# A change to a kernel

A Trainium2 kernel in raw Bass. Each change is traced through the code before it is run; then its result is given, and at the end why.

## The inputs

From the reference program:

~~~python
D_MODEL = 1024
BATCH = 1
SEQ = 512
DEPTH = 1
GRID_W = 64
CTX_LEN = 256
EPS = 1e-6
NA_HEADS = 8
HEAD_DIM = 64
NA_WIDTH = NA_HEADS * HEAD_DIM
NA_ROWS = 8
NA_COLS = 16
ROPE_THETA = 10000.0
SSD_HEADS = 8
SSD_HEAD_DIM = 64
SSD_WIDTH = SSD_HEADS * SSD_HEAD_DIM
SSD_GROUPS = 2
SSD_STATE = 128
SSD_CONV = 3
SSD_CHUNK = 128
GN = SSD_GROUPS * SSD_STATE
XBC_WIDTH = SSD_WIDTH + 2 * GN
MIX_WIDTH = NA_WIDTH + SSD_WIDTH
IN_WIDTH = 3 * NA_WIDTH + SSD_WIDTH + XBC_WIDTH + 2 * SSD_HEADS
D_FF = 2816
FFN_CONV = 3
N_MIXERS = 2
ATT_Q_HEADS = 16
ATT_KV_HEADS = 4
ATT_GROUP = ATT_Q_HEADS // ATT_KV_HEADS
ATT_HEAD_DIM = 64
WINDOW = 128
ATT_BLOCK = 128
REL_BUCKETS = 32
REL_MAX_DIST = 128
RET_HEADS = 4
RET_QK_DIM = D_MODEL // RET_HEADS
RET_V_DIM = 2 * RET_QK_DIM
RET_CHUNK = 128
ROPE_BASE = 10000.0
FFN_HIDDEN = -(-8 * D_MODEL // (3 * 256)) * 256
_drawn_inputs = setup_inputs
def setup_inputs(seed=0):
    out = dict(first_inputs(seed))
    for name, value in second_inputs(seed + 1).items():
        if name != "x":
            out[name + "_2"] = value
    return out
def setup_inputs(seed=0):
    import zlib
    import numpy as np
    out = dict(_drawn_inputs(seed))
    spreads = {}
    factors = {'ctx': 17.372,
     'rpb': 7.085,
     'ssd_conv_b': 8.0,
     'ssd_d': 8.0,
     'ffn_conv_b': 8.0,
     'att_sink_2': 8.0,
     'mix_norm_pre_2': 4.493,
     'mix_norm_post_2': 3.291,
     'ffn_norm_pre_2': 3.019,
     'ffn_norm_post_2': 4.415,
     'c_ctx': 5.075}
    for name, (base, spread) in spreads.items():
        noise = np.random.default_rng([zlib.crc32(name.encode()), seed]).standard_normal(out[name].shape)
        drawn = base * np.exp(spread * noise) if base else spread * noise
        out[name] = __import__('jax').numpy.asarray(drawn.astype(out[name].dtype))
    for name, factor in factors.items():
        out[name] = (out[name] * factor).astype(out[name].dtype)
    return out
~~~

## The kernel

This version passes the check below. Parts that the changes do not touch are left out, as marked.

~~~python
from contextlib import ExitStack
import concourse.bass as bass
import numpy as np
from concourse import mybir
ALU = mybir.AluOpType
ACT = mybir.ActivationFunctionType
F32 = mybir.dt.float32
F32R = mybir.dt.float32r
AX_X = mybir.AxisListType.X
P = 128
D = 1024
DC = D // P
S = 512
CTX = 256
# ... lines 15 to 21 left out
QH = 16
BUCKETS, MAX_DIST, WINDOW = 32, 128, 128
NEG = -1e30
BLK = 2048
# ... lines 26 to 51 left out
A_KT, A_KCT, A_X, A_XST, A_BT, A_CT, A_COS, A_SIN, A_TMP = 10752, 12800, 13824, 17920, 19968, 20992, 22016, 22528, 23040
# ... lines 53 to 73 left out
def build(nc, T):
    es = ExitStack()
    with es:
# ... lines 77 to 80 left out
        ps = [es.enter_context(nc.psum_tensor(f"bank{i}", [P, 512], F32)) for i in range(8)]
# ... lines 82 to 137 left out
        half_used = sem("half_used")
        tile_free = sem("tile_free")
# ... lines 140 to 167 left out
        brow_dram = nc.dram_tensor("bias_rows", (16, 512), F32, kind="Internal").ap()
        copies_dram = nc.dram_tensor("bias_copies", (16, P, 512), F32, kind="Internal").ap()
        block = es.enter_context(nc.Block())
        row_slot = [ada[:, 0:BLK], ada[:, BLK:], A(A_ACC1, BLK), A(A_ACC1 + BLK, BLK)]
        X, XR, HC = A(A_X, DC, S), A(A_XR, DC, S), A(A_HCTX, DC, CTX)
        row1, row2 = A(A_ROW1, 1024), A(A_ROW2, 1024)
        HID = A(A_HID, FC, S)
        q1, kT, kcT, vcT = A(A_QT, 4, S), A(A_KT, 4, S), A(A_KCT, 4, CTX), A(A_VCT, 4, CTX)
# ... lines 176 to 178 left out
        cosT, sinT, tmp = A(A_COS, S), A(A_SIN, S), A(A_TMP, 4, 512)
# ... lines 180 to 195 left out
        def load_ada(eng, src, c, off=0):
            eng.wait_ge(ada_used, c - 1 + off)
            s = c % 2
            eng.dma_start(ada[:, s * BLK:(s + 1) * BLK], src).then_inc(ada_in[s], 16)
        def load_block(sp, b, off=0):
            if b >= 2 or not isinstance(off, int):
                sp.wait_ge(lo_done, (b - 1) + off)
            src = T["w"][bass.ds(b + off, 1)].rearrange("a p n -> p (a n)")
            sp.dma_start(w_raw[b % 2][:], src).then_inc(raw_in[b % 2], 16)
# ... lines 205 to 217 left out
        def chunk_products(b, ft, bank, k, first=0, final=DC - 1):
            hi, lo = (w[b % 2][:, :].rearrange("p (f k n) -> p f k n", f=2, k=DC) for w in (w_hi, w_lo))
            for m, (w, x) in enumerate(((hi, h_hi), (hi, h_lo), (lo, h_hi))):
                last = nc.tensor.matmul(bank[:, :], w[:, ft, k, :], x[:, k, :], start=k == first and m == 0, stop=k == final and m == 2)
            return last
        def products(pe, b, ft, bank, off=0):
            if ft == 0:
                pe.wait_ge(lo_done, b + 1 + off)
            for k in range(DC):
                last = chunk_products(b, ft, bank, k)
# ... lines 228 to 243 left out
        def down_products(pe, b, off, gslot, bank_free=None):
# ... lines 245 to 260 left out
            pe.wait_ge(tile_free, bank_free)
# ... lines 262 to 288 left out
        def squares(act, r, c, src, buf, n=S, scale=1.0):
# ... lines 290 to 292 left out
            nc.scalar.activation(buf[:, k % 2, 0:n], src, ACT.Square, scale=scale).then_inc(sq_done, 1)
        def add_squares(dve, r, c, buf, n=S):
# ... lines 295 to 300 left out
            s = buf[:, 2, 0:n] if r != 1 else tmp[:, 3, 0:n]
            if c == 0:
                nc.vector.tensor_copy(s, buf[:, k % 2, 0:n]).then_inc(sq_used, 1)
            else:
                nc.vector.tensor_tensor(s, s, buf[:, k % 2, 0:n], ALU.add).then_inc(sq_used, 1)
        def mean(pe, r, buf, bank, n=S):
            pe.wait_ge(sq_used, 8 * r + 8)
            s = buf[:, 2, 0:n] if r != 1 else tmp[:, 3, 0:n]
            for t in range(n // P):
                last = nc.tensor.matmul(ps[bank][:, t:t + 1], s[:, t * P:(t + 1) * P], con_("mean")[:, 0:1], start=True, stop=True)
            last.then_inc(mean_done, 1)
        def mean_head(pe, r, buf, bank):
            pe.wait_ge(sq_used, 8 * r + 7)
            for t in range(4):
                nc.tensor.matmul(ps[bank][:, t:t + 1], buf[:, 2, t * P:(t + 1) * P], con_("mean")[:, 0:1], start=t == 0, stop=False)
        def mean_last(pe, r, buf, bank):
            pe.wait_ge(sq_done, 8 * r + 8)
            for t in range(4):
                last = nc.tensor.matmul(ps[bank][:, t:t + 1], buf[:, 1, t * P:(t + 1) * P], con_("mean")[:, 0:1], start=False, stop=t == 3)
# ... lines 320 to 324 left out
        def root(act, r, bank, n=S, eps="eps"):
            act.wait_ge(mean_done, r + 1)
            nc.scalar.activation(rcol[r], ps[bank][:, 0:n // P], ACT.Sqrt, bias=con_(eps)).then_inc(root_done, 1)
# ... lines 328 to 330 left out
        def spread(pe, r, bank, n=S, of=None):
# ... lines 332 to 334 left out
            for t in range(n // P):
                last = nc.tensor.matmul(ps[bank][:, t * P:(t + 1) * P], col[:, t:t + 1].to_broadcast([P, P]), ident, start=True, stop=True)
            return last
        def affine(act, m, gain, shift, xn, hb, aside=None, turned=None):
            for c in range(DC):
                k = 8 * m + c
                act.wait_ge(xn_done, k + 1)
                src = turned(c) if turned else xn[:, c % 2, :] if m else X[:, c, :]
                if c == 0 and m in (1, 2):
                    nc.scalar.activation(h_hi[:, c, :], src, ACT.Identity, bias=shift(c), scale=gain(c)).then_inc(aff_done, 1)
                    continue
                nc.scalar.activation(h_hi[:, c, :], src, ACT.Identity, bias=shift(c), scale=gain(c))
                if k >= 2:
                    act.wait_ge(h_low, k - 1)
                nc.scalar.activation(hb[:, c % 2, :], src, ACT.Identity, bias=shift(c),
                                     scale=gain(c)).then_inc(aff_done, 1)
                if c == 2 and aside:
                    aside()
        def normalise(dve, link, m, src, xn, hb, bank, gain, shift, aside=None):
            for c in range(DC + 1):
                if c < DC:
# ... lines 356 to 358 left out
                    nc.vector.tensor_tensor(xn[:, c % 2, :], src[:, c, :], ps[bank][:, :], ALU.mult).then_inc(xn_done, 1)
                if c == 0:
                    dve.wait_ge(xn_done, 8 * m + 1)
                    link(nc.vector.tensor_scalar(hb[:, 0, :], xn[:, 0, :], gain, shift, ALU.mult, ALU.add))
# ... lines 363 to 392 left out
        for c in range(0, 6, 2):
            src = [(bT, k * 128) if k < 4 else (bcT, (k - 4) * 128) for k in (c, c + 1)]
            TR.append(([v[:, f, at:at + 128] for v, at in src for f in range(2)],
# ... lines 396 to 399 left out
        NG = 16
        SCORE1, TURN1, WEIGH1 = (4, 5, 6, 0), (1, 2), (7, 3)
        prob1, pt1 = [A(at, 512) for at in A_PROB], [A(at, 4, 256) for at in A_PT]
        def attention1_pe(pe, turns):
            s = at1
            def scores(G):
# ... lines 406 to 408 left out
                if t == 0:
                    pe.wait_ge(tile_free, 21 + j)
                for part in range(2):
                    for odd in range(2):
                        rows, bank = slice(64 * odd, 64 * odd + 64), ps[SCORE1[(2 * G + odd) % 4]]
                        keys = kcT[rows, j, :] if part else tokens(kT[rows, j, :], KEY_COL[t], 32)
                        last = nc.tensor.matmul(bank[:, 256 * part:256 * part + 256], q1[rows, j, t * 128:(t + 1) * 128], keys,
# ... lines 416 to 418 left out
            def turn(G, odd):
# ... lines 420 to 423 left out
                else:
                    pe.wait_ge(tile_free, 22 + u)
# ... lines 426 to 429 left out
            def weigh(G):
# ... lines 431 to 434 left out
                elif G == 1:
                    pe.wait_ge(tile_free, 24)
# ... lines 437 to 455 left out
        def attention1_act(act, turns):
            s = at1
            def exp(G, odd):
# ... lines 459 to 462 left out
                nc.scalar.activation(prob1[u % 4], ps[SCORE1[u % 4]][:, :], ACT.Exp, scale=-1.0, bias=neg_max[:, u % 16:u % 16 + 1],
                                     accum_out=row_sum[:, u % 16:u % 16 + 1]).then_inc(s["probs"], 1)
            def copy(G, odd):
                u = 2 * G + odd
                act.wait_ge(s["ptr"], u + 1)
                if u == 0:
                    act.wait_ge(tile_free, 24)
                if G >= 2:
                    act.wait_ge(s["pv"], G - 1)
                nc.scalar.activation(pt1[G % 2][:, :, 128 * odd:128 * odd + 128],
                                     ps[TURN1[u % 2]][:, :].rearrange("p (k q) -> p k q", k=4), ACT.Copy).then_inc(s["pt"], 1)
            def out_high(G):
                act.wait_ge(s["pv"], G + 1)
                hi, lo, src = out1(G)
                nc.scalar.activation(hi, src, ACT.Copy).then_inc(s["ohi"], 1)
            for G in turns:
                if G == 2:
                    copy(0, 0)
                    copy(0, 1)
                if G < NG:
                    exp(G, 0)
                    exp(G, 1)
                if 2 <= G <= NG:
                    copy(G - 1, 0)
                    copy(G - 1, 1)
                if G >= 2:
                    out_high(G - 2)
        def attention1_dve(dve, turns):
            s = at1
            def top(G, odd):
                j, t, u = G // 4, G % 4, 2 * G + odd
                local = ps[SCORE1[u % 4]][:, 0:256].rearrange("p (r c) -> p r c", r=ROWS)
                col = slice(u % 16, u % 16 + 1)
                dve.wait_ge(s["scores"], u + 1)
                nc.vector.tensor_reduce(ctx_top[:, col], ps[SCORE1[u % 4]][:, 256:512], AX_X, ALU.min).then_inc(s["top"], 1)
                dve.wait_ge(s["top"], u + 1)
                nc.vector.tensor_tensor_reduce(out=local, in0=local, in1=bias_w[VARIANT[t]][:, :, 2 * j + odd, :], scale=-1.0,
                                               scalar=ctx_top[:, col], op0=ALU.add, op1=ALU.min,
                                               accum_out=neg_max[:, col]).then_inc(s["nmax"], 1)
            def inverse(G):
                two = slice(2 * G % 16, 2 * G % 16 + 2)
                dve.wait_ge(s["probs"], 2 * G + 2)
                nc.vector.reciprocal(row_inv[:, two], row_sum[:, two]).then_inc(s["rinv"], 1)
            def out_low(G):
                dve.wait_ge(s["ohi"], G + 1)
                hi, lo, src = out1(G)
                nc.vector.tensor_tensor(lo, src, hi, ALU.subtract).then_inc(s["olo"], 1)
            for G in turns:
                if G < NG:
                    top(G, 0)
# ... lines 513 to 519 stand in the diff
                    if q == 0:
                        dve.wait_ge(hi_done, B_OUT + 2)
                    if q == 3:
                        dve.wait_ge(lo_done, B_OUT + 1)
                    part = slice(q * 512, q * 512 + 512)
                    last = nc.vector.tensor_tensor(w_lo[1][:, part], w_raw[1][:, part], w_hi[1][:, part], ALU.subtract)
                    if q == 3:
                        last.then_inc(lo_done, 1)
                if G >= 4:
                    out_low(G - 4)
                if G in (NG + 1, NG + 2):
                    d = G - NG - 1
                    nc.vector.tensor_tensor(rows_of[:, d], row_parts[:, 128 * d:128 * d + 128].unsqueeze(1).to_broadcast([P, 8, 128]),
                                            con_("rowhead").unsqueeze(2).to_broadcast([P, 8, 128]), ALU.mult).then_inc(sd["rows"], 1)
        def attention1_pool(pool):
            s = at1
            for u in range(2 * NG):
                pool.wait_ge(s["rinv"], u // 2 + 1)
                nc.gpsimd.tensor_scalar(prob1[u % 4], prob1[u % 4], row_inv[:, u % 16:u % 16 + 1], 1.0,
                                        ALU.mult, ALU.mult).then_inc(s["norm"], 1)
                if u in (9, 13, 17, 21):
                    q = (u - 9) // 4
                    if q == 0:
                        pool.wait_ge(hi_done, B_OUT + 1)
                        pool.wait_ge(half_used, 2 * (B_OUT - 1))
                    part = slice(q * 512, q * 512 + 512)
                    last = nc.gpsimd.tensor_tensor(w_lo[0][:, part], w_raw[0][:, part], w_hi[0][:, part], ALU.subtract)
                    if q == 3:
                        last.then_inc(lo_done, 1)
        NG = 16
        q2, k2 = view(over, A2_Q - A_OVER, QH, 512), view4(over, A2_K - A_OVER, 4, 2, 512)
        b2 = view4(arena, A2_BIAS, 2, 4, 384)
        prob2, pt2 = A(A2_PROB, 8, 384), view4(arena, A2_PT, 2, 3, 512)
        vt2, vtok2 = view(ada, 0, 2, 512), view4(ada, 1024, 4, 4, 64)
        SCORE2, O_AHEAD = (4, 5, 6), ((2, 0), (2, 1), (3, 0))
        def span2(G):
            g, t = G // 4, G % 4
            lo, hi = max(t - 1, 0), min(t + 1, 3) + 1
            return g, t, lo, hi
        def place2(hq):
            return 256 * (hq % 2) + 128 * (hq // 2)
        def out2(G, h):
            g, t = G // 4, G % 4
            return h[:, 2 * g:2 * g + 2, t * 128:(t + 1) * 128]
        def attention2_pe(pe, ahead):
# ... lines 565 to 574 left out
            def turn(G, hq):
                g, t, lo, hi = span2(G)
                pe.wait_ge(s["norm"], 4 * G + hq + 1)
                if G == 0:
                    pe.wait_ge(tile_free, F_QKV + 9 + hq)
# ... lines 580 to 605 left out
            for G in range(1, NG + 2):
                if G == 4:
                    pe.wait_ge(tile_free, F_UP2)
# ... lines 609 to 628 left out
        def attention2_act(act, ahead):
            s = at2
            def exp(G, hq):
# ... lines 632 to 637 left out
                nc.scalar.activation(prob2[:, u % 8, 0:w], ps[SCORE2[u % 3]][:, 0:w], ACT.Exp, scale=-1.0, bias=neg_max[:, u % 16:u % 16 + 1],
# ... lines 639 to 686 left out
        def attention2_dve(dve, link, ahead):
            s = at2
            if ahead == 1:
                link(nc.vector.tensor_scalar(neg_sink, par_("sink"), -1.0, None, ALU.mult))
            def top(G, hq):
# ... lines 692 to 697 left out
                nc.vector.tensor_tensor_reduce(out=ps[SCORE2[u % 3]][:, 0:w], in0=ps[SCORE2[u % 3]][:, 0:w], in1=b2[:, g % 2, hq, off:off + w], scale=-1.0,
                                               scalar=neg_sink[:, h:h + 1], op0=ALU.add, op1=ALU.min,
                                               accum_out=neg_max[:, u % 16:u % 16 + 1]).then_inc(s["nmax"], 1)
            def sink_input(G, pair):
                two, h = pair_of(G, pair), 4 * (G // 4) + 2 * pair
                dve.wait_ge(s["nmax"], 4 * G + 2 * pair + 2)
                nc.vector.tensor_tensor(sink_in[:, two], neg_max[:, two], par_("sink")[:, h:h + 2], ALU.add).then_inc(s["sinkin"], 1)
            def inverse(G, pair):
                two = pair_of(G, pair)
                dve.wait_ge(s["sinke"], 2 * G + pair + 1)
                link(nc.vector.tensor_tensor(row_sum[:, two], row_sum[:, two], sink_e[:, two], ALU.add))
                nc.vector.reciprocal(row_inv[:, two], row_sum[:, two]).then_inc(s["rinv"], 1)
# ... lines 710 to 727 left out
            if ahead == 2:
                inverse(0, 0)
# ... lines 730 to 732 left out
                inverse(0, 1)
# ... lines 734 to 736 left out
            for G in range(1, NG + 2):
                if 2 <= G < NG:
                    top(G, 0)
                if 2 <= G <= NG:
                    inverse(G - 1, 1)
# ... lines 742 to 748 left out
                if G < NG:
                    inverse(G, 0)
# ... lines 751 to 792 left out
        def ssd_pool():
# ... lines 794 to 801 left out
            for n in range(8):
# ... lines 803 to 809 left out
                if d == 1:
                    pool.wait_ge(sd["t"], 2 * c + 2)
                    nc.gpsimd.tensor_tensor(carry[2 * c], carry[2 * c], carry[2 * c + 1], ALU.add).then_inc(sd["both"], 1)
# ... lines 813 to 903 left out
        def ssd_act(act):
            nc.scalar.activation(row_sel, con_("rowchunk").unsqueeze(2).to_broadcast([P, 4, 128]), ACT.Copy).then_inc(sd["rows"], 1)
            for n in range(1, 9):
# ... lines 907 to 909 left out
                for half in range(2):
                    m = 2 * n - 2 + half
                    act.wait_ge(sd["bc"], m + 1)
                    for h in range(4):
                        at = c * 8 + 4 * half + h
                        last = nc.scalar.activation(decay[(n - 1) % 4][:, 4 * half + h, :], ps[1 + m % 3][:, h * 128:(h + 1) * 128], ACT.Relu,
                                                    scale=-1.0, bias=cscol[:, d, at:at + 1])
                    last.then_inc(sd["dmin"], 1)
                act.wait_ge(sd["dmin"], 2 * n)
                nc.scalar.activation(decay[(n - 1) % 4], decay[(n - 1) % 4], ACT.Exp, scale=-1.0).then_inc(sd["dexp"], 1)
# ... lines 920 to 934 left out
        def ssd_dve(dve, link):
            for n in range(10):
                d, k, c = n % 2, n // 2, ORDER[n % 2][n // 2]
                new = state0[:, d, :] if k == 0 else hin[:, 4 * d + AFTER[d][k], :]
                if k:
# ... lines 940 to 942 left out
                    link(nc.vector.tensor_tensor(heads(new), heads(old), dec, ALU.mult))
                dve.wait_ge(sd["st"], n + 1)
                if k:
                    nc.vector.tensor_tensor(new, new, ps[5 + d][:, :], ALU.add).then_inc(sd["stf"], 1)
# ... lines 947 to 969 left out
            def y_out(c):
                dve.wait_ge(sd["y"], c + 1)
                for f in range(4):
                    dst = xsT[:, f, c * 128:(c + 1) * 128]
                    last = nc.vector.scalar_tensor_tensor(out=dst, in0=dst, scalar=par_("d")[:, f:f + 1],
                                                          in1=ps[5 + c % 2][:, f * 128:(f + 1) * 128], op0=ALU.mult, op1=ALU.add)
# ... lines 976 to 1002 left out
        def _(sp):
# ... lines 1004 to 1039 left out
            src = bass.AP(tensor=brow_dram.tensor, offset=0, ap=[[512, QH], [0, P], [1, 512]])
            sp.wait_ge(brow_out, 16)
            sp.dma_start(copies_dram, src).then_inc(copies_out, 16)
# ... lines 1043 to 1063 left out
            def load_bias2(g):
                src = bass.AP(tensor=copies_dram.tensor, offset=4 * g * 512 * P + P - 1, ap=[[511, P], [512 * P, 4], [1, 384]])
                sp.dma_start(b2[:, g % 2], src).then_inc(bias2_in[g % 2], 16)
# ... lines 1067 to 1088 left out
        def _(pool):
# ... lines 1090 to 1103 left out
            def plain_sum(f):
# ... lines 1105 to 1107 left out
                else:
                    pool.wait_ge(sqf_used, f)
                    nc.gpsimd.tensor_tensor(SQF[:, 2, :], SQF[:, 2, :], SQF[:, f % 2, :], ALU.add).then_inc(sqf_used, 1)
# ... lines 1111 to 1127 left out
            def left_sums(q0):
                for t in range(4):
                    pool.wait_ge(o_scaled, 2 * (q0 + t) + 1)
                    nc.gpsimd.tensor_tensor(XRT[:, t, 0:512], XRT[:, t, 0:512], turn_sum[:, t % 2, 0:512], ALU.add).then_inc(add_left, 1)
# ... lines 1132 to 1138 left out
        def _(pe):
# ... lines 1140 to 1171 left out
            def w_in_tile(n, off=0, ctx=True):
                pe.wait_ge(tile_free, n - 3 + off)
# ... lines 1174 to 1198 left out
            def turn_group(k):
                if k >= 2:
                    pe.wait_ge(tr_out, k - 1)
                if k == 0:
                    pe.wait_ge(tile_free, 8)
# ... lines 1204 to 1210 left out
                for m, src in enumerate(TR[k][0]):
                    last = nc.tensor.transpose(ps[6 + k % 2][:, m * 128:(m + 1) * 128], src, ident)
# ... lines 1213 to 1250 left out
            pe.wait_ge(tile_free, 20)
# ... lines 1252 to 1259 left out
            def tiles(b0, f0, turns):
                with pe.Fori(0, turns) as i:
                    for n in range(4):
                        pe.wait_ge(tile_free, f0 + n - 3 + 4 * i)
                        products(pe, b0 + n // 2, n % 2, ps[n], 2 * i)
            def last_turn(b, f):
                for n in (0, 1):
                    pe.wait_ge(tile_free, f + n - 3)
                    products(pe, b, n, ps[n])
                pe.wait_ge(tile_free, f)
# ... lines 1270 to 1327 left out
            pe.wait_ge(tile_free, F_UP)
# ... lines 1329 to 1341 left out
            def one_tile(b0, f0, n):
                pe.wait_ge(tile_free, f0 + n - 3)
# ... lines 1344 to 1367 left out
            pe.wait_ge(tile_free, F_QKV + 4)
# ... lines 1369 to 1375 left out
            pe.wait_ge(tile_free, F_QKV + 6)
# ... lines 1377 to 1429 left out
            def down_rows(b0, g0, bank_free):
# ... lines 1431 to 1433 left out
                for ts in ((2, 3), (0, 1)):
                    if ts[0] == 0:
                        pe.wait_ge(tile_free, bank_free)
# ... lines 1437 to 1465 left out
        def _(act):
# ... lines 1467 to 1492 left out
            for c in range(DC):
                nc.scalar.activation(hc_hi[:, c, :], HC[:, c, :], ACT.Identity, bias=mod1[:, c, 1:2], scale=gain1[:, c, 1:2]).then_inc(hctx_high, 1)
                act.wait_ge(hctx_high, 2 * c + 1)
                nc.scalar.activation(HC[:, c, :], HC[:, c, :], ACT.Identity, bias=mod1[:, c, 1:2],
                                     scale=gain1[:, c, 1:2]).then_inc(hctx_high, 1)
            taps = 0
            for n, (kind, j) in enumerate(KINDS):
                if n == 5:
                    load_ada(act, T["ada1"][10], 10)
                if 5 <= n < 15:
                    c = 2 * n + 1 if n < 9 else n + 9
                    load_ada(act, T["ada1"][c], c)
                if n == 8:
                    act.wait_ge(brow_out, 16)
                if kind in ("xs", "b", "c"):
                    m = {"xs": 0, "b": 4, "c": 6}[kind] + j
                    todo = [({"xs": xsT, "b": bT, "c": cT}[kind], ps[n % 4][:, :], tmp[:, 2, :], half_used, tile_free)]
                    if n < N_CTX:
                        todo.append(({"xs": xscT, "b": bcT}[kind], ps[4 + n % 2][:, 0:CTX], tmp[:, 3, 0:CTX], ctx_done, ctx_free))
                    for dst, src, buf, made, summed in todo:
                        act.wait_ge(made, n + 1)
                        if taps:
                            act.wait_ge(tap_silu, taps)
                        taps += 1
                        nc.scalar.activation(buf, src, ACT.Identity, bias=conv[:, 3, m:m + 1],
                                             scale=conv[:, 1, m:m + 1]).then_inc(tap_done, 1)
                        act.wait_ge(summed, n + 1)
                        nc.scalar.activation(dst[:, j, :], buf, ACT.Silu).then_inc(tap_silu, 1)
                if kind == "v":
                    act.wait_ge(half_used, n + 1)
                    act.wait_ge(tile_free, n)
                    for t in range(4):
                        last = nc.scalar.activation(v_win[t][:, j, :].rearrange("p (r c) -> p r c", r=ROWS),
                                                    tokens(ps[n % 4][:, :], KEY_COL[t], 32), ACT.Copy)
                    last.then_inc(tile_free, 1)
                if kind == "z" and j == 0:
                    act.wait_ge(dt_done, 1)
                    nc.scalar.activation(dtraw[:, 0:S], ps[6][0:32, :], ACT.Copy)
                    nc.scalar.activation(dtraw[:, S:], ps[7][0:32, 0:CTX], ACT.Copy).then_inc(dt_act, 1)
                if kind == "z" and j == 1:
                    nc.scalar.activation(neg_a, par_("alog"), ACT.Exp).then_inc(dt_act, 1)
                    act.wait_ge(dt_dve, 1)
                    nc.scalar.activation(dt_col[1], dt_col[1], ACT.Exp).then_inc(dt_act, 1)
                    act.wait_ge(dt_dve, 3)
                    nc.scalar.activation(dt_col[3], dt_col[2], ACT.Ln).then_inc(dt_act, 1)
                if n == 23:
                    attention1_act(act, range(1, 2))
                if kind == "z":
# ... lines 1541 to 1547 stand in the diff
                    for q in range(4):
                        to, of = slice(32 * q, 32 * q + 32), slice(32 * (q ^ 1), 32 * (q ^ 1) + 32)
                        last = nc.scalar.activation(tmp[to, 2 + j % 2, :], ps[n % 4][of, :], ACT.Copy)
                    last.then_inc(rot_done, 1)
                for k in TR_AFTER.get(n, ()):
                    act.wait_ge(tr_done, k + 1)
                    if k == 16:
                        act.wait_ge(ada_used, 24)
                    nc.scalar.activation(TR[k][1], ps[6 + k % 2][:, :], ACT.Copy).then_inc(tr_out, 1)
                if n % 2 and n < 23:
                    high(act, n // 2 + 2)
                if 5 <= n < 8:
                    load_ada(act, T["ada1"][2 * n + 2], 2 * n + 2)
                if kind == "q" and j == 0:
                    act.wait_ge(sd["col"], 1)
                    nc.scalar.activation(wend, tmp48, ACT.Exp).then_inc(sd["wend"], 1)
                    act.wait_ge(sd["wend"], 1)
                    nc.scalar.activation(ecum, cscol, ACT.Exp)
                    nc.scalar.activation(cdec[:, :], ps[5][:, 96:192], ACT.Exp).then_inc(sd["wend"], 1)
                if kind == "q" and j == 2:
                    attention1_act(act, range(1))
            attention1_act(act, range(2, 4))
            high(act, B_OUT + 1)
            attention1_act(act, range(4, NG + 2))
            ssd_act(act)
            def gate(b0, f0, conv_taps, u, i=0, split=True):
                act.wait_ge(tile_free, f0 + 2 * u - 2 + 4 * i)
                act.wait_ge(half_used, 2 * b0 + 2 * u + 1 + 4 * i)
                buf, bank = HB2[:, u % 2, :], ps[2 * (u % 2)]
                if conv_taps:
                    j = 2 * i + u
                    nc.scalar.activation(buf, bank[:, :], ACT.Identity, bias=fconv[:, 3, bass.ds(j, 1)],
                                         scale=fconv[:, 1, bass.ds(j, 1)]).then_inc(tap_done, 1)
                    act.wait_ge(tile_free, f0 + 2 * u + 1 + 4 * i)
                    nc.scalar.activation(buf, buf, ACT.Silu).then_inc(tap_silu, 1)
                else:
                    nc.scalar.activation(buf, bank[:, :], ACT.Silu).then_inc(tap_silu, 1)
                if split:
                    high(act, b0 + u + 2, 2 * i)
            def glu(b0, f0, conv_taps, n):
                if conv_taps:
                    high(act, b0 + 2)
                    gate(b0, f0, conv_taps, 0, split=False)
                    gate(b0, f0, conv_taps, 1)
# ... lines 1592 to 1601 left out
            def down_act(b0, f_end, squares_of, blocks_after):
                act.wait_ge(tile_free, f_end)
# ... lines 1604 to 1635 left out
            for n in range(8):
                act.wait_ge(tile_free, F_OUT + n + 1)
# ... lines 1638 to 1644 left out
            def both_squares(f):
                act.wait_ge(down_free, f + 1)
                squares(act, 3, f, XR[:, f, :], SQ2, scale=final_eps[:, f:f + 1])
# ... lines 1648 to 1661 left out
            def qk_highs(n):
# ... lines 1663 to 1667 left out
                else:
                    for k in range(2):
                        last = nc.scalar.activation(q2[0:64, 2 * (n - 4) + k, :], ps[n % 4][64 * k:64 * k + 64, :], ACT.Copy, scale=0.125)
# ... lines 1671 to 1706 left out
            def y_statistic(q, t):
# ... lines 1708 to 1714 left out
                nc.scalar.activation(y_inverse[:, t:t + 1], y_part[:, 2 * t + 1:2 * t + 2], ACT.Sqrt, bias=y_mean[:, t:t + 1],
                                     scale=1.0 / D).then_inc(o_root, 1)
            def x_statistic(t):
# ... lines 1718 to 1721 left out
                nc.scalar.activation(x_inverse[:, t:t + 1], x_part[:, 2 * t:2 * t + 1], ACT.Sqrt, bias=x_mean[:, t:t + 1],
                                     scale=1.0 / D).then_inc(x_root, 1)
                act.wait_ge(x_inv, t + 1)
                nc.scalar.activation(XN[:, t, 512:D], XRT[:, t, 512:D], ACT.Copy, scale=x_inverse[:, t:t + 1]).then_inc(xn_right, 1)
# ... lines 1726 to 1730 left out
            affine(act, 3, lambda c: gain4[:, c:c + 1], lambda c: mod2[:, 24 + c:25 + c], None, HB2, turned=lambda c: ps[4 + c % 4][:, :])
            glu(B_UP2, F_UP2, False, 2)
            act.wait_ge(tile_free, F_UP2 + 44)
# ... lines 1734 to 1750 left out
        def _(dve):
            link = Chain(dve, dve_ch)
            def add_ada1(c):
                s = c % 2
                dve.wait_ge(ada_in[s], 16 * (c // 2 - 3))
                for f in range(2):
                    at, src = 2 * (c - 8) + f, ada[:, s * BLK + f * D:s * BLK + (f + 1) * D]
                    last = nc.vector.tensor_tensor_reduce(out=src, in0=src, in1=row1, scale=1.0, scalar=par_("adab")[:, 16 + at:17 + at],
                                                          op0=ALU.mult, op1=ALU.add, accum_out=modb[:, at:at + 1])
                last.then_inc(ada_used, 1)
            def add_ada2(j, off=0):
                s = j % 2
                dve.wait_ge(ada_in[s], 16 * ((24 + j) // 2 - 3) + 8 * off)
                for f in range(2):
                    src = ada[:, s * BLK + f * D:s * BLK + (f + 1) * D]
                    last = nc.vector.tensor_tensor_reduce(out=src, in0=src, in1=row2, scale=1.0, scalar=0.0, op0=ALU.mult,
                                                          op1=ALU.add, accum_out=dots[:, 2 * s + f:2 * s + f + 1])
                last.then_inc(ada_used, 1)
                dve.wait_ge(ada_used, 24 + j + 1 + off)
                two = bass.ds(2 * j + 2 * off, 2)
                nc.vector.tensor_tensor(mod2[:, two], dots[:, 2 * s:2 * s + 2], par_("adab2")[:, two], ALU.add).then_inc(mod2_part, 1)
            def outer_taps(buf, src, w, m, n, done):
                link(nc.vector.scalar_tensor_tensor(out=buf[:, 1:n], in0=src[:, 0:n - 1], scalar=w[:, 0, m], in1=buf[:, 1:n],
                                                    op0=ALU.mult, op1=ALU.add))
                nc.vector.scalar_tensor_tensor(out=buf[:, 0:n - 1], in0=src[:, 1:n], scalar=w[:, 2, m], in1=buf[:, 0:n - 1],
                                               op0=ALU.mult, op1=ALU.add).then_inc(done, 1)
            for c in range(DC):
                add_squares(dve, 0, c, SQ1)
            for c in range(DC):
                add_squares(dve, 1, c, SQ1, CTX)
            scale_of(dve, 0)
            dve.wait_ge(scale_out, 1)
            for c in range(DC):
                nc.vector.tensor_tensor(X[:, c, :], X[:, c, :], ps[4][:, :], ALU.mult).then_inc(xn_done, 1)
            scale_of(dve, 1)
            dve.wait_ge(modt_done, 1)
            link(nc.vector.tensor_tensor(mod1, ps[6][:, 0:32].rearrange("p (a b) -> p a b", b=2),
                                         par_("adab")[:, 0:16].unsqueeze(2).to_broadcast([P, 16, 2]), ALU.add))
            nc.vector.scalar_tensor_tensor(out=gain1, in0=mod1[:, 8:16, :], scalar=1.0,
                                           in1=par_("norm1").unsqueeze(2).to_broadcast([P, 8, 2]), op0=ALU.add,
                                           op1=ALU.mult).then_inc(mod_ready, 1)
            for c in range(DC):
                dve.wait_ge(aff_done, c + 1)
                nc.vector.tensor_tensor(h_lo[:, c, :], HB1[:, c % 2, :], h_hi[:, c, :], ALU.subtract).then_inc(h_low, 1)
                if c == 1:
                    dve.wait_ge(scale_out, 2)
                    nc.vector.tensor_tensor(HC, HC, ps[5][:, 0:CTX].unsqueeze(1).to_broadcast([P, DC, CTX]), ALU.mult).then_inc(hctx_scaled, 1)
                if c in (3, 5):
                    k = (c - 3) // 2
                    dve.wait_ge(row1_done, 1)
                    nc.vector.tensor_copy(row1[:, 512 * k:512 * k + 512], ps[2 + k][:, :]).then_inc(row1_out, 1)
            for c in range(0, DC, 2):
                dve.wait_ge(hctx_high, 2 * c + 4)
                nc.vector.tensor_tensor(hc_lo[:, c:c + 2, :], HC[:, c:c + 2, :], hc_hi[:, c:c + 2, :], ALU.subtract).then_inc(hctx_low, 1)
            dve.wait_ge(wdt_h, 1)
# ... lines 1806 to 1812 stand in the diff
                if turned is None:
                    for q in range(4):
                        to, of = slice(32 * q, 32 * q + 32), slice(32 * (q ^ 1), 32 * (q ^ 1) + 32)
# ... lines 1816 to 1825 stand in the diff
                r = dt_col
                if j == 0:
                    dve.wait_ge(sd["tr"], 1)
                    link(nc.vector.tensor_tensor(r[0], ps[4][:, 0:96].rearrange("p (c m) -> p c m", c=6),
                                                 par_("dtb").unsqueeze(1).to_broadcast([P, 6, 16]), ALU.add))
                    nc.vector.scalar_tensor_tensor(out=r[1], in0=r[0], scalar=-1.0, in1=r[0], op0=ALU.mult, op1=ALU.min).then_inc(dt_dve, 1)
                    dve.wait_ge(dt_act, 3)
                    nc.vector.tensor_scalar(r[2], r[1], 1.0, None, ALU.add).then_inc(dt_dve, 1)
                    dve.wait_ge(dt_dve, 2)
                    link(nc.vector.tensor_scalar(r[3], r[2], -1.0, None, ALU.add))
                    nc.vector.tensor_tensor(r[1], r[1], r[3], ALU.subtract).then_inc(dt_dve, 1)
                elif j == 1:
                    dve.wait_ge(dt_dve, 3)
                    dve.wait_ge(dt_act, 4)
                    link(nc.vector.tensor_scalar(neg_a, neg_a, -1.0, None, ALU.mult))
                    link(nc.vector.reciprocal(r[2], r[2]))
                    link(nc.vector.tensor_tensor(r[1], r[1], r[2], ALU.mult))
                    link(nc.vector.tensor_tensor(r[3], r[3], r[1], ALU.add))
                    link(nc.vector.scalar_tensor_tensor(out=dtok[:, :, 0:16], in0=r[0], scalar=0.0, in1=r[3], op0=ALU.max, op1=ALU.add))
                    link(nc.vector.tensor_tensor(dtok[:, :, 16:32], dtok[:, :, 0:16], neg_a.unsqueeze(1).to_broadcast([P, 6, 16]), ALU.mult))
                    for d in range(2):
                        last = nc.vector.tensor_copy(dt_rep[d], dtok[:, 0:4, 16 + 8 * d:24 + 8 * d].unsqueeze(2).to_broadcast([P, 4, 4, 8]))
                    last.then_inc(sd["tok"], 1)
                elif j == 2:
                    dve.wait_ge(sd["cs"], 2)
                    link(nc.vector.tensor_copy(wdt_hl[:, :], ps[5][:, 192:448]))
                    link(nc.vector.scalar_tensor_tensor(out=row_parts, in0=wdt_hl[:, :], scalar=con_("rowlow"), in1=ps[5][:, 192:448],
                                                        op0=ALU.mult, op1=ALU.add))
                    link(nc.vector.tensor_copy(cscol, ps[5][:, 0:96].rearrange("p (d m) -> p d m", d=2)))
                    tot = ps[5][:, 96:192].rearrange("p (c d h) -> p d c h", c=6, d=2)
                    for d in range(2):
                        last = nc.vector.tensor_tensor(tmp48[:, d, :].rearrange("p (c h) -> p c h", c=6), tot[:, d],
                                                       cscol[:, d, :].rearrange("p (c h) -> p c h", c=6), ALU.subtract)
                    last.then_inc(sd["col"], 1)
            taps = 0
            for n, (kind, j) in enumerate(KINDS):
                if kind == "z":
                    dt_step(j)
                    continue
                bank, cbank = ps[n % 4], ps[4 + n % 2][:, 0:CTX]
                if n and kind != "v":
                    dve.wait_ge(tile_free, n)
                if n < N_CTX and kind in "kv":
                    dve.wait_ge(ctx_done, n + 1)
                    if kind == "k":
                        nc.vector.tensor_scalar(kcT[:, j, :], cbank, -1.0, None, ALU.mult).then_inc(ctx_free, 1)
                    else:
                        nc.vector.tensor_copy(vcT[:, j, :], cbank).then_inc(ctx_free, 1)
                if kind != "v" and n < 23:
                    dve.wait_ge(half_used, n + 1)
                if kind == "k":
                    rope(bank, kT[:, j, :], 1.0)
# ... lines 1878 to 1884 stand in the diff
                    dve.wait_ge(tap_done, taps)
                    outer_taps(tmp[:, 2, :], bank, conv, slice(m, m + 1), S, tile_free)
                    if n < N_CTX:
                        taps += 1
                        dve.wait_ge(tap_done, taps)
                        outer_taps(tmp[:, 3, 0:CTX], cbank, conv, slice(m, m + 1), CTX, ctx_free)
                if n == 3:
                    dve.wait_ge(brow_done, 1)
                    nc.vector.tensor_tensor(brow, ps[7][0:16, :], negrow, ALU.add).then_inc(brow_sb, 1)
                if 4 <= n < 8:
                    add_ada1(2 * n)
                    add_ada1(2 * n + 1)
                if 8 <= n < 16:
                    add_ada1(n + 8)
                if n == 15:
                    dve.wait_ge(ada_used, 24)
                    nc.vector.scalar_tensor_tensor(out=gain2, in0=modb[:, 16:24], scalar=1.0, in1=par_("norm2"), op0=ALU.add,
                                                   op1=ALU.mult).then_inc(modb_ready, 1)
                if n == 20:
                    dve.wait_ge(sd["wend"], 2)
                    for d in range(2):
                        w = wend[:, d, :].rearrange("p (c h) -> p c h", c=6)
                        last = nc.vector.tensor_tensor(w, w, dtok[:, :, 8 * d:8 * d + 8], ALU.mult)
                    last.then_inc(sd["wend"], 1)
                if n == 21:
                    dve.wait_ge(bias_in, 16 * 3 * ROWS)
                    attention1_dve(dve, range(1))
            dve.wait_ge(sd["wend"], 3)
            attention1_dve(dve, range(2, NG + 4))
            ssd_dve(dve, link)
            dve.wait_ge(x_again, 16)
            def add_output(n):
                dve.wait_ge(half_used, 2 * B_OUT + n + 1)
                nc.vector.scalar_tensor_tensor(out=XR[:, n, :], in0=ps[n % 4][:, :], scalar=modb[:, n:n + 1], in1=XR[:, n, :],
                                               op0=ALU.mult, op1=ALU.add).then_inc(tile_free, 1)
            add_output(0)
            add_output(1)
            dve.wait_ge(hi_done, B_OUT + 3)
            nc.vector.tensor_tensor(w_lo[0][:], w_raw[0][:], w_hi[0][:], ALU.subtract).then_inc(lo_done, 1)
            for n in range(8):
                if n >= 2:
                    add_output(n)
                if n < DC - 1:
                    add_squares(dve, 2, n, SQ2)
            scale_of(dve, 2)
            dve.wait_ge(scale_out, 3)
            normalise(dve, link, 1, XR, XN2, HB2, 4, gain2[:, 0:1], modb[:, 8:9])
# ... lines 1932 to 1935 left out
            def gated(u, i=0):
                j, buf, bank = 2 * i + u, HB2[:, u % 2, :], 2 * (u % 2)
                dve.wait_ge(tap_done, 14 + u + 1 + 2 * i)
                outer_taps(buf, ps[bank], fconv, bass.ds(j, 1), S, tile_free)
# ... lines 1940 to 1943 left out
                nc.vector.tensor_tensor(HID[:, bass.ds(j, 1), :].rearrange("p a n -> p (a n)"), buf, ps[bank + 1][:, :],
                                        ALU.mult).then_inc(tile_free, 1)
            dve.wait_ge(row2_out, 2)
            with dve.Fori(0, 10) as i:
                link.loop(i, 2)
                gated(0, i)
                gated(1, i)
                link.end(10)
# ... lines 1952 to 1955 left out
            def down_dve(g0, with_ada):
# ... lines 1957 to 1964 left out
                if with_ada:
# ... lines 1966 to 1968 left out
                    link(nc.vector.scalar_tensor_tensor(out=gain3, in0=mod2[:, 8:16], scalar=1.0, in1=par_("mixpre"), op0=ALU.add, op1=ALU.mult))
                    nc.vector.tensor_tensor(gain3, gain3, par_("final"), ALU.mult)
                    nc.vector.scalar_tensor_tensor(out=gain4, in0=mod2[:, 32:40], scalar=1.0, in1=par_("ffnpre"), op0=ALU.add, op1=ALU.mult)
# ... lines 1972 to 1977 left out
            for f in range(DC):
                dve.wait_ge(half_used, 2 * (B_DOWN + 7) + f + 1)
                nc.vector.scalar_tensor_tensor(out=XR[:, f, :], in0=ps[f][:, :], scalar=modb[:, 24 + f:25 + f], in1=XR[:, f, :],
                                               op0=ALU.mult, op1=ALU.add).then_inc(down_free, 1)
# ... lines 1982 to 1988 left out
            normalise(dve, link, 2, XR, XN2, HB2, 5, gain3[:, 0:1], mod2[:, 0:1], residual_scale)
# ... lines 1990 to 1993 left out
            for n in range(12):
                if n >= 10:
                    attention2_dve(dve, link, n - 9)
                dve.wait_ge(half_used, 2 * B_QKV + n + 1)
                bank = ps[n % 4]
                if n < 2:
                    dve.wait_ge(qk_high, n + 1)
                    for k in range(4):
                        to, of = slice(64 * (k % 2), 64 * (k % 2) + 64), slice(64 * (k // 2), 64 * (k // 2) + 64)
                        last = nc.vector.tensor_tensor(k2[to, 2 * n + k // 2, 1, :], bank[of, :], k2[to, 2 * n + k // 2, 0, :], ALU.subtract)
                elif n < 4:
                    last = nc.vector.tensor_copy(vt2[:, n - 2, :], bank[:, :])
                else:
                    dve.wait_ge(qk_high, n - 1)
                    for k in range(2):
                        last = nc.vector.scalar_tensor_tensor(out=q2[64:128, 2 * (n - 4) + k, :], in0=bank[64 * k:64 * k + 64, :], scalar=0.125,
                                                              in1=q2[0:64, 2 * (n - 4) + k, :], op0=ALU.mult, op1=ALU.subtract)
                last.then_inc(tile_free, 1)
# ... lines 2012 to 2016 left out
            attention2_dve(dve, link, 0)
            def add_row(q, t, post):
                dve.wait_ge(o_sq, 2 * q + 1)
                nc.vector.tensor_scalar(y_mean[:, t:t + 1], y_part[:, 2 * t:2 * t + 1], 1.0 / D, EPS, ALU.mult, ALU.add).then_inc(o_bias, 1)
# ... lines 2021 to 2031 left out
                nc.vector.tensor_tensor(XRT[:, t, 512:D], XRT[:, t, 512:D], turn_sum[:, t % 2, 512:D], ALU.add).then_inc(add_right, 1)
            def right_square(t):
                dve.wait_ge(add_right, t + 1)
                right = XRT[:, t, 512:D]
                nc.vector.tensor_tensor_reduce(out=turn_sum[:, t % 2, 512:D], in0=right, in1=right, scale=1.0, scalar=0.0, op0=ALU.mult,
                                               op1=ALU.add, accum_out=x_part[:, 2 * t + 1:2 * t + 2]).then_inc(x_right, 1)
                dve.wait_ge(x_right, t + 1)
                nc.vector.tensor_scalar(x_mean[:, t:t + 1], x_part[:, 2 * t + 1:2 * t + 2], 1.0 / D, EPS, ALU.mult, ALU.add).then_inc(x_bias, 1)
# ... lines 2040 to 2055 left out
            def gated2(u, i=0):
                dve.wait_ge(tap_silu, 36 + u + 1 + 2 * i)
                dve.wait_ge(half_used, 2 * B_UP2 + 2 * u + 2 + 4 * i)
                nc.vector.tensor_tensor(HID[:, bass.ds(2 * i + u, 1), :].rearrange("p a n -> p (a n)"), HB2[:, u % 2, :],
                                        ps[2 * (u % 2) + 1][:, :], ALU.mult).then_inc(tile_free, 2)
# ... lines 2061 to 2110 left out
def kernel(**inputs):
# ... lines 2112 to 2127 left out
    order = [COLS[kind] // P + j for kind, j in KINDS]
# ... lines 2129 to 2171 left out
    T = {k[:-5]: nc.dram_tensor(k, v.shape, mybir.dt.from_np(v.dtype), kind="ExternalInput").ap() for k, v in arrays.items()}
    T["out"] = nc.dram_tensor("out_dram", (P, 4, D), F32, kind="ExternalOutput").ap()
# ... lines 2174 to 2177 left out
~~~

## The check

Each version is built for the chip and then run in the instruction-level simulator with its race detector on. The run must end, and the outputs must be finite and agree with the reference within bounds. A version can fail by a data race, a semaphore race, a deadlock, NaN or inf, wrong values, a read of memory that it has not written, or a refusal by the build. The simulator fills memory that was never written with NaN and refuses most reads of bytes that still belong to an earlier tile. The race detector takes semaphore waits and drains, with what follows from them, as order. Queue order serves between TensorE's matmuls and transposes, except in the row-tile case below; on another engine it does not order a compute instruction's write after an earlier compute instruction's read, whatever the distance. It also counts as data races, when nothing orders them, two engines on one PSUM bank and 32-partition quadrant, reads included; two matmuls from different row tiles of one tiling mode into one bank and quadrant; and two Pool instructions in which different Q7 cores both read or both write the same 16 partitions, the cores being counted from each operand's start partition. A wait on an engine's compute instruction covers its earlier compute instructions. Most reads of SBUF or PSUM bytes last written under another tensor's name are refused, padding included.

## Change 1, to the kernel above

~~~diff
--- before.py
+++ after.py
@@ -513,7 +513,8 @@
                     top(G, 1)
                 if G == 1:
                     inverse(0)
-                if 2 <= G < NG + 1:
+                    inverse(1)
+                if 3 <= G < NG + 1:
                     inverse(G - 1)
                 if G in (7, 9, 11, 13):
                     q = (G - 7) // 2
@@ -1541,7 +1542,7 @@
                     act.wait_ge(half_used, n + 1)
                     act.wait_ge(tile_free, n)
                     nc.scalar.activation(zT[:, j, :], ps[n % 4][:, :], ACT.Silu).then_inc(tile_free, 1)
-                if kind == "q":
+                if kind == "q" and j < 3:
                     act.wait_ge(half_used, n + 1)
                     act.wait_ge(tile_free, n - 1)
                     act.wait_ge(tap_silu, taps)
@@ -1806,7 +1807,7 @@
             nc.vector.tensor_tensor(wdt_parts[:, :, 16:32], wdt[:].rearrange("p (k n) -> p k n", k=DC), wdt_parts[:, :, 0:16], ALU.subtract).then_inc(wdt_ready, 1)
             dve.wait_ge(con2_in, 16)
             dve.wait_ge(cs_in, 16)
-            def rope(src, dst, scale, turned=None):
+            def rope(src, dst, scale, turned=None, windows=False):
                 if turned is not None:
                     dve.wait_ge(rot_done, turned + 1)
                 nc.vector.scalar_tensor_tensor(out=tmp[:, 0, :], in0=src[:, :], scalar=scale, in1=cosT, op0=ALU.mult, op1=ALU.mult)
@@ -1816,10 +1817,12 @@
                         last = nc.vector.scalar_tensor_tensor(out=tmp[to, 1, :], in0=src[of, :], scalar=scale, in1=sinT[to],
                                                               op0=ALU.mult, op1=ALU.mult)
                     link(last)
-                    nc.vector.tensor_tensor(dst, tmp[:, 0, :], tmp[:, 1, :], ALU.add).then_inc(tile_free, 1)
-                    return
-                link(nc.vector.scalar_tensor_tensor(out=tmp[:, 1, :], in0=tmp[:, 2 + turned % 2, :], scalar=scale, in1=sinT,
-                                                    op0=ALU.mult, op1=ALU.mult))
+                    if not windows:
+                        nc.vector.tensor_tensor(dst, tmp[:, 0, :], tmp[:, 1, :], ALU.add).then_inc(tile_free, 1)
+                        return
+                else:
+                    link(nc.vector.scalar_tensor_tensor(out=tmp[:, 1, :], in0=tmp[:, 2 + turned % 2, :], scalar=scale, in1=sinT,
+                                                        op0=ALU.mult, op1=ALU.mult))
                 one, two = (tmp[:, k, :].rearrange("p (r t c) -> p r t c", r=ROWS, t=4) for k in range(2))
                 nc.vector.tensor_tensor(dst.rearrange("p (t r c) -> p r t c", t=4, r=ROWS), one, two, ALU.add).then_inc(tile_free, 1)
             def dt_step(j):
@@ -1878,7 +1881,7 @@
                 elif kind == "q":
                     if j == 3:
                         attention1_dve(dve, range(1, 2))
-                    rope(bank, q1[:, j], 0.125, j)
+                    rope(bank, q1[:, j], 0.125, j if j < 3 else None, windows=True)
                 elif kind in ("xs", "b", "c"):
                     m = {"xs": 0, "b": 4, "c": 6}[kind] + j
                     taps += 1
~~~

### Trace

1. The hunks in order.
 - Attention DVE loop: `inverse(1)` now runs at G == 1, and the range for `inverse(G - 1)` starts at 3. Touches row_sum and row_inv columns 2:4, and semaphores `probs` and `rinv`.
 - ACT: the rotation branch runs only for q tiles j = 0..2. For j = 3 its waits on half_used, tile_free and tap_silu, its four copies out of ps[n % 4] and one rot_done increment go away.
 - `rope` gains `windows`, and its first lines are otherwise unchanged.
 - `rope` body: with `turned` None and `windows` set, the shifted products read `src[of, :]` in PSUM and the window-ordered add follows.
 - The q call passes `j if j < 3 else None, windows=True`.

2. Hunk 1, trip counts. Before, inverse(0) ran at G = 1 and inverse(1) at G = 2. Now G = 1 runs 0 and 1, G = 2 runs none, G = 3 runs inverse(2), and G = 16 runs inverse(15). Each G from 0 to 15 occurs once, so rinv still ends at 16 and its order is unchanged.

3. Does inverse(1) deadlock in the early call `attention1_dve(dve, range(1, 2))`? It waits probs 4. ACT reaches that through `if n == 23: attention1_act(act, range(1, 2))`, which issues exp(1,0) and exp(1,1). Their inputs are scores 3 and 4 and the neg_max columns, and DVE's top(1,0) and top(1,1) precede inverse(1) in the same call. ACT's n = 23 call stands before the kind branches and needs nothing from rope 23. No cycle appears in the printed lines.

4. Does an earlier rinv = 2 let Pool go too early? Pool waits `rinv, u // 2 + 1`. For u = 2 and 3 it multiplies prob1[2] and prob1[3] by row_inv columns 2 and 3. Those probabilities were finished by exp before probs 4, and DVE waited on that before the reciprocal. The chain exp, reciprocal, Pool is semaphored, so the suspicion closes.

5. rot_done counts. It reaches 3 instead of 4. `dve.wait_ge(rot_done, turned + 1)` asks at most for 3, at j = 2, and j = 3 passes None and skips the wait. No printed waiter asks for 4.

6. Values and layout at j = 3. `first = src * 0.125 * cosT` goes to tmp[:, 0]. For q in 0..3, rows 32q take src rows 32(q^1) times sinT[to], so 0-31 takes 32-63 and the reverse, and likewise 64-127. That is the permutation ACT copied before. The add then uses the (t r c) destination, as the turned path did. One operand is in PSUM and one in SBUF, which the Trainium skill allows, since it limits a VectorE instruction to one tensor input from PSUM. The VectorE hang rule concerns two SBUF inputs, so it is not met. For k tiles, `windows` is False and the return is kept.

7. tmp hazards. At n = 23 DVE waits tile_free 23, which by count includes rope 22's final add, so tmp[0] and tmp[1] may be overwritten. `link(last)` orders the products before the add. The removed `tap_silu` and `tile_free, n - 1` waits protected ACT's write of tmp[:, 3], which no longer happens. Later, `copy` for u = 0 still waits tile_free 24 before pt1 is written.

8. Who orders PE's tile 23 before DVE's new reads of ps[3]? The q tiles are n = 20..23: `pe.wait_ge(tile_free, 21 + j)` in scores and the n == 23 lines agree. Tile 23 uses ps[23 % 4] = ps[3]. DVE's general wait reads `if kind != "v" and n < 23: dve.wait_ge(half_used, n + 1)`. For n = 22 it asks for 23; for n = 23 it is skipped. Before, the gap was covered indirectly: ACT waited half_used 24, copied, and raised rot_done to 4, on which rope waited before touching src. The diff removes both the ACT wait and the rope wait for j = 3.

9. What is left on DVE ahead of rope 23: tile_free 23, raised by DVE and ACT consumers of tiles 0..22; scores 3 and 4; top; probs 2 and 4. tile_free 23 says nothing about tile 23's matmuls. probs 4 comes from ACT, whose printed path to exp(1,1) no longer holds half_used 24, since ACT's last printed half_used wait is 23 at n = 22. So the new inverse(1) adds a later time but no link to the end of tile 23.

10. Could scores 4 cover it? A wait on a PE instruction covers earlier PE instructions, so this closes the gap only if both scores(1) matmuls are issued after tile 23's last matmul. The PE lines around `pe.wait_ge(tile_free, 20)` are left out. The visible evidence leans the other way. `top(0, ...)` stands after n == 21, ahead of rope 22, so scores(0) apparently does not sit behind tile 23. ACT runs exp(1) before its old wait for half_used 24, and DVE runs top(1) before rope 23. `chunk_products` also permits issue by chunk with scores between chunks. If scores(1) falls before tile 23's last chunk, scores 4 does not cover the remaining chunks.

11. Consequence in that case: DVE reads ps[3], all quadrants, while PE may still be accumulating there. The Trainium skill says TensorE writing and VectorE reading one bank and quadrant together is a collision, with wrong data for the reader. In the check it is a data race even when the timing happens to be late.

12. Other removed ordering. `weigh(1)` uses bank 3 and waits tile_free 24, which rope 23's final add raises, so PE's later reuse of ps[3] is held back. ACT's later `high(act, B_OUT + 1)` may hold its own waits; those lines are left out and are not counted as a fault.

13. Weighing. The inverse move, the rotation arithmetic, rot_done and tmp all close. The remaining place is rope 23's first read of ps[3]: every printed wait that reached half_used 24 has gone, and only an unprinted PE order could replace it. The forecast is a data race between TensorE and VectorE on bank 3, with a pass possible only if scores(1) is queued after the whole of tile 23.

Verdict before the run: it fails with a data race (chance of passing: 35 in 100).

### Result

The version failed with a data race.

~~~text
PsumBankConflict: PSUM bank conflict (core 0): DVE READ(bank3) and the earlier PE WRITE(bank3) both use PSUM bank 3, partitions 0-31, and nothing orders them: the earlier instruction is PE instruction #1114 and engine DVE is only synchronized with PE instructions through #1090.
Prior Instruction I-2043 :  PE Matmult out=[dt.float32@bank3_set:[[512, 128], [1, 512]]] in=[dt.float32r@h_hi_set+3584:[[4096, 128], [1, 512]], dt.float32r@w_lo1_set+1920:[[2048, 128], [1, 128]]] start_tensor_calc=False stop_tensor_calc=True tile_size=(128, 128) tile_position=(0, 0)  update:S[half_used]++1
Current Instruction I-7826 : DVE TensorScalarPtr out=[dt.float32@arena_set+23040:[[28672, 128], [1, 512]]] in=[dt.float32@bank3_set:[[512, 128], [1, 512]], 0.125, dt.float32@arena_set+22016:[[28672, 128], [1, 512]]] op0=AluOpType.mult reverse0=False op1=AluOpType.mult reverse1=False apply_transpose=False is_tensor_scalar_addr=False is_scalar_tensor_tensor=True is_tensor_tensor_scan=False negate_second_output=False 
~~~

## Trying a fix

Step 8 found it: the message's bank3 Matmult, PE instruction #1114 raising half_used, is unordered before DVE's cosT product, since DVE knows PE only through #1090. A wait for half_used 24 after `attention1_dve(dve, range(1, 2))` supplies the order without delaying that call.

~~~diff
--- before.py
+++ after.py
@@ -1882,4 +1882,5 @@
                     if j == 3:
                         attention1_dve(dve, range(1, 2))
+                        dve.wait_ge(half_used, n + 1)
                     rope(bank, q1[:, j], 0.125, j if j < 3 else None, windows=True)
                 elif kind in ("xs", "b", "c"):
~~~

At n = 23 the new wait asks for 24, so all of rope's bank 3 reads follow tile 23. It sits where the `rot_done` wait stood in effect, after top(1), so it should close no cycle. The remaining risk is `high(act, B_OUT + 1)`, which lost ACT's wait for half_used 24; the early `high(act, b0 + 2)` in `glu` makes a wait of its own likely. No semaphore count changes, and `tile_free` 24 again follows the matmuls. Chance of passing: 88 in 100.

The patched version passed the check.

The run confirms that a DVE wait for `half_used` 24 clears the reported conflict and closes no cycle; the patched version was not run on a chip. The patch cures the fault, adds no more order than the deleted `rot_done` path gave, and gives up no part of the change. Dropping the guard `n < 23` instead would put the wait ahead of `attention1_dve(dve, range(1, 2))`, and whether that closes a cycle depends on left-out PE lines. The forecast's remark on `high` is a guess at left-out lines.

## Why change 1 failed

The rule that decides the case is on the Trainium skill's PSUM page: two engines on one bank and quadrant collide, so waits, direct or through another engine, have to order the read after the tile's last matmul. The guard `if kind != "v" and n < 23:` exempts tile 23 from DVE's own wait. Before the change ACT waited `half_used, n + 1`, copied the bank and raised `rot_done`, on which rope waited.

On hardware the reader could get wrong data if the read met or preceded the write; that was not run.

The trace in hindsight. The forecast was right. Steps 8 and 10 decided it: 8 found half_used 24 gone, 10 argued that scores 4 need not cover tile 23.

Step 9 says the path to exp(1,1) "no longer holds half_used 24". It never did: before the change the `n == 23` call already preceded that wait in ACT's loop. Step 3 says that call "stands before the kind branches". It stands after the xs/b/c and v ones and before the q one.

Step 10 says that scores 4 closes the gap "only if both scores(1) matmuls" come after tile 23's last matmul. The printed loops issue four matmuls per turn, and it is enough that the one that raises scores 4 comes after it. Step 10 also rested on left-out PE lines, and its chunk-interleaving was a guess. The message settles that doubt: nothing DVE had waited on, scores 4 included, reached #1114. The patched version bears this out, since the one added wait was enough.

To carry over. When a change lets a consumer read a PSUM bank directly instead of through another engine's copy, check that the consumer's own wait, or a chain of waits that still reaches it, orders the read after the last matmul into that bank and quadrant. Look for a loop guard that exempts one trip from the consumer's own wait.
